# A change to a kernel

A Trainium2 kernel in Tile. Each change is traced through the code before it is run; then its result is given, and at the end why.

## The inputs

From the reference program:

~~~python
D_MODEL = 1024
BATCH = 1
SEQ = 1024
DEPTH = 1
GRID_W = 64
CTX_LEN = 256
H_A = 8
KV_A = 2
G_A = H_A // KV_A
DH_A = 64
WINDOW = 128
BLOCK = 128
BAND = BLOCK + 2 * WINDOW
H_B = 8
NOPE_B = 64
ROPE_B = 32
V_B = 64
Q_RANK = 384
KV_RANK = 256
MLA_SCALE = (NOPE_B + ROPE_B) ** -0.5
W_QA = H_A * DH_A
W_KA = KV_A * DH_A
W_VA = KV_A * DH_A
IN_WIDTHS = (W_QA, W_KA, W_VA, Q_RANK, KV_RANK, ROPE_B)
IN_DIM = sum(IN_WIDTHS)
SPLIT_POINTS = tuple(int(v) for v in np.cumsum(IN_WIDTHS)[:-1])
MIX_DIM = H_A * DH_A + H_B * V_B
N_EXPERTS = 16
CAP_FACTOR = 2
D_FF = 512
ROPE_BASE = 10000.0
EPS = 1e-6
kernel_name = "hybrid_swa_mla_ec_moe_dit"
_drawn_inputs = setup_inputs
def setup_inputs(seed: int = 0) -> dict:
    key = jax.random.key(seed)
    ks = jax.random.split(key, 20)
    f32 = jnp.float32
    L = DEPTH
    def nrm(k, shape, scale):
        return jax.random.normal(k, shape, f32) * scale
    return {
        "x": nrm(ks[0], (BATCH, SEQ, D_MODEL), 1.0),
        "c": nrm(ks[1], (BATCH, D_MODEL), 1.0),
        "ctx": nrm(ks[2], (BATCH, CTX_LEN, D_MODEL), 1.0),
        "c_ctx": nrm(ks[3], (D_MODEL,), 1.0),
        "w_mod": nrm(ks[4], (L, D_MODEL, 6 * D_MODEL), 0.5 * D_MODEL ** -0.5),
        "b_mod": nrm(ks[5], (L, 6 * D_MODEL), 0.01),
        "norm_attn": 1.0 + nrm(ks[6], (L, D_MODEL), 0.02),
        "norm_ffn": 1.0 + nrm(ks[7], (L, D_MODEL), 0.02),
        "w_in": nrm(ks[8], (L, D_MODEL, IN_DIM), D_MODEL ** -0.5),
        "sink": nrm(ks[9], (L, H_A), 0.5),
        "q_norm": 1.0 + nrm(ks[10], (L, Q_RANK), 0.02),
        "kv_norm": 1.0 + nrm(ks[11], (L, KV_RANK), 0.02),
        "w_q_up": nrm(ks[12], (L, Q_RANK, H_B * (NOPE_B + ROPE_B)), Q_RANK ** -0.5),
        "w_kv_up": nrm(ks[13], (L, KV_RANK, H_B * (NOPE_B + V_B)), KV_RANK ** -0.5),
        "w_out": nrm(ks[14], (L, MIX_DIM, D_MODEL), MIX_DIM ** -0.5),
        "w_router": nrm(ks[15], (L, D_MODEL, N_EXPERTS), D_MODEL ** -0.5),
        "w_gate": nrm(ks[16], (L, N_EXPERTS, D_MODEL, D_FF), D_MODEL ** -0.5),
        "w_up": nrm(ks[17], (L, N_EXPERTS, D_MODEL, D_FF), D_MODEL ** -0.5),
        "w_down": nrm(ks[18], (L, N_EXPERTS, D_FF, D_MODEL), D_FF ** -0.5),
        "norm_final": 1.0 + nrm(ks[19], (D_MODEL,), 0.02),
    }
def setup_inputs(seed=0):
    import zlib
    import numpy as np
    out = dict(_drawn_inputs(seed))
    spreads = {}
    factors = {'ctx': 3.433,
     'b_mod': 8.0,
     'norm_attn': 8.0,
     'norm_ffn': 8.0,
     'sink': 8.0,
     'q_norm': 8.0,
     'kv_norm': 8.0,
     'w_q_up': 3.516,
     'norm_final': 2.836}
    for name, (base, spread) in spreads.items():
        noise = np.random.default_rng([zlib.crc32(name.encode()), seed]).standard_normal(out[name].shape)
        drawn = base * np.exp(spread * noise) if base else spread * noise
        out[name] = __import__('jax').numpy.asarray(drawn.astype(out[name].dtype))
    for name, factor in factors.items():
        out[name] = (out[name] * factor).astype(out[name].dtype)
    return out
~~~

## The kernel

This version passes the check below. Parts that the changes do not touch are left out, as marked.

~~~python
from contextlib import ExitStack
import numpy as np
import concourse.bass as bass
import concourse.tile as tile
from concourse import mybir
from concourse._compat import with_exitstack
from concourse.masks import make_identity
F32 = mybir.dt.float32
F32R = mybir.dt.float32r
BF = mybir.dt.bfloat16
I32 = mybir.dt.int32
AF = mybir.ActivationFunctionType
OP = mybir.AluOpType
AX = mybir.AxisListType
PSUM = bass.MemoryType.PSUM
DRAM = bass.MemoryType.DRAM
D = 1024
S = 1024
CL = 256
NT = 8
NCT = 2
NK = NT + NCT
WIN = 1440
HA = 8
HB = 8
SC_A = 0.125
SC_B = 96 ** -0.5
NE = 16
# ... lines 29 to 32 left out
def f32(ap):
    return ap.bitcast(F32)
# ... lines 35 to 37 left out
def tile_backbone(ctx: ExitStack, tc, x, c, ctxt, c_ctx, w_mod, b_mod, norm_attn, norm_ffn, w_in,
# ... lines 39 to 47 left out
    class Pool:
        def __init__(self, name, side="left", space=None):
            kw = dict(name=name, bufs=1, side=side, reuse_waits="tile")
            if space is not None:
                kw["space"] = space
            self.g = tc.tile_pool(**kw)
            self.p = self.g.__enter__()
        def tile(self, shape, dt, name, bufs=1, tag=None):
            return self.p.tile(shape, dt, name=name, tag=tag or name, bufs=bufs)
        def close(self):
            self.g.__exit__(None, None, None)
# ... lines 59 to 62 left out
    def copy(eng, o, i, scale=None):
        if eng is act:
            if scale is None:
                act.activation(o, i, AF.Copy)
            else:
                act.activation(o, i, AF.Copy, scale=scale)
        else:
            eng.tensor_copy(o, i)
# ... lines 71 to 76 left out
    mixd = [dram.tile([D, 512], F32, f"mixd{i}") for i in range(2)]
    rcd = dram.tile([HA + HB, S], F32, "rcd")
    mrd = dram.tile([1, 2 * D], F32, "mrd")
    modd = dram.tile([4, D], F32, "modd")
    con = Pool("con")
    ident = con.tile([128, 128], F32, "ident")
    make_identity(nc, ident)
    identb = con.tile([128, 128], BF, "identb")
    dve.tensor_copy(identb, ident)
    vc = con.tile([128, 21], F32, "vc")
    cs = con.tile([128, 2, 8], F32, "cs")
    vr = con.tile([21, 128], F32, "vr")
    nc.sync.dma_start(out=vr[0:8], in_=c.rearrange("b (k p) -> (b k) p", p=128))
    nc.sync.dma_start(out=vr[8:16], in_=c_ctx.rearrange("(k p) -> k p", p=128))
    nc.sync.dma_start(out=vr[16:19], in_=q_norm.rearrange("l (k p) -> (l k) p", p=128))
# ... lines 92 to 98 stand in the diff
    pool.memset(neghalf, -0.5)
    def rstd_of(p, ss, n):
        r = p.tile([128, 1], F32, "rstd", bufs=4)
        pool.tensor_scalar(r, ss, 1.0 / n, EPS, op0=OP.mult, op1=OP.add)
        pool.tensor_tensor(out=r, in0=r, in1=neghalf, op=OP.pow)
# ... lines 104 to 109 left out
    p1a = Pool("p1a", side="right")
    p1c = Pool("p1c", side="right")
    cq = p1c.tile([128, NT, 384], F32, "cq")
    ra = p1c.tile([128, NT, 128], F32, "ra")
    qa = p1a.tile([128, NT, 512], F32, "qa")
    ka = p1a.tile([128, NK, 128], F32, "ka")
    va = p1a.tile([128, NK, 128], F32, "va")
    mq = p1a.tile([128, 3, 128], F32, "mq")
    mlr = p1b.tile([128, 2, 128], BF, "mlr")
    ph1 = Pool("ph1")
    shb = ph1.tile([128, D], F32, "shb")
    scb = ph1.tile([128, D], F32, "scb")
    ph1b = Pool("ph1b")
    wmp = Pool("wmp", side="right")
    psa = Pool("psa", space=PSUM)
    def bank(tag, shape=(128, 512)):
        return psa.tile(list(shape), F32, tag, bufs={"s": 3, "x": 2, "m": 3}[tag])
# ... lines 127 to 150 left out
        src = xr[t * 128:(t + 1) * 128] if t < NT else cr[(t - NT) * 128:(t - NT + 1) * 128]
# ... lines 152 to 159 left out
        act.activation(sjunk, xt, AF.Square, accum_out=ss)
# ... lines 161 to 192 left out
    def front(t, hs=None):
# ... lines 194 to 196 left out
        for sl in (slice(0, D),) if hs is None else [slice(512 * i, 512 * i + 512) for i in hs]:
# ... lines 198 to 203 left out
        hh, hl = hb[:, 0], hb[:, 1]
# ... lines 205 to 213 left out
        t1 = ph1b.tile([128, 512], F32, "rt1")[:, :nh * w]
# ... lines 215 to 226 left out
    ORDER = (0, 1, 2, 3, 4, 5, 6, 8, 9, 7)
# ... lines 228 to 248 left out
        pl = ph1b if lat and t != ORDER[-1] else p1b
        kt = t + NCT if lat else t - NT
        pk = ps[1] if lat else ps[0]
# ... lines 252 to 254 left out
        def first():
            act.activation(va[:, kt], pk[:, 128:256], AF.Copy)
            junk = ph1b.tile([128, 512], F32, "rt1") if lat else cjunk
            ss = pl.tile([128, 4], F32, "ss2", bufs=2)
            act.activation(junk[:, 0:256], pz[:, o:o + 256], AF.Square, accum_out=ss[:, 0:1])
            rs.append(rstd_of(pl, ss[:, 0:1], 256))
            if lat:
                act.activation(junk[:, 0:256], pk[:, 256:512], AF.Square, accum_out=ss[:, 1:2])
                act.activation(junk[:, 256:384], pz[:, 0:128], AF.Square, accum_out=ss[:, 2:3])
                pool.tensor_add(ss[:, 3:4], ss[:, 1:2], ss[:, 2:3])
                rs.append(rstd_of(pl, ss[:, 3:4], 384))
            else:
                act.activation(ka[:, kt], pk[:, 0:128], AF.Copy)
                act.activation(kr[:, kt], pz[:, 256:288], AF.Copy)
# ... lines 269 to 273 left out
        def ropes():
            if lat:
                rope(ka[:, kt].rearrange("p (h w) -> p h w", w=64),
                     pk[:, 0:128].rearrange("p (h w) -> p h w", w=64), ra[:, t], 64, 2, dve)
                rope(kr[:, kt].rearrange("p (h w) -> p h w", w=32),
                     pz[:, 384:416].rearrange("p (h w) -> p h w", w=32), rb[:, t], 32, 1, dve)
                rope(qa[:, t].rearrange("p (h w) -> p h w", w=64),
                     ps[0].rearrange("p (h w) -> p h w", w=64), ra[:, t], 64, 8, pool)
# ... lines 282 to 289 left out
    def win_split(k):
# ... lines 291 to 296 left out
        wil.append(l_)
    def late_consts():
        pool.memset(mq, 0.0)
        pool.affine_select(out=mq[:, 0], in_=mq[:, 0], pattern=[[1, 128]], compare_op=OP.is_ge, fill=NEG,
                           base=0, channel_multiplier=-1)
        pool.affine_select(out=mq[:, 2], in_=mq[:, 2], pattern=[[-1, 128]], compare_op=OP.is_ge, fill=NEG,
# ... lines 303 to 309 stand in the diff
    win_load(2)
    win_load(3)
    stats(0)
    mod_finish()
    wmp.close()
# ... lines 315 to 324 left out
    EV = {}
# ... lines 326 to 366 left out
    EV[1] = evac(1, ps01[1])
# ... lines 368 to 373 left out
    def swap():
        nc.sync.dma_start(out=scb, in_=mrd[0:1, D:].to_broadcast([128, D]))
        nc.sync.dma_start(out=shb, in_=mrd[0:1, 0:D].to_broadcast([128, D]))
    wqf = []
    def q_load():
        for k in range(3):
# ... lines 380 to 387 stand in the diff
    cq0 = []
    macc1 = ph1b.tile([128, 512], F32, "macc1")
    mbrow = qa[0:1, NT - 1, :]
# ... lines 391 to 416 left out
    def step(t, k):
# ... lines 418 to 425 left out
        if i + 1 == NK and k >= 5:
            cq0.append(cq_pe(0, k - 5))
    for t in ORDER[2:]:
        ps = proj((t,), lambda k, pss, t=t: step(t, k))[0]
        EV[t] = evac(t, ps)
    phw.close()
# ... lines 432 to 441 stand in the diff
        dve.scalar_tensor_tensor(cql[:, k, sl], pt, vc[:, 16 + k:17 + k], f32(cqh[:, k, sl]),
# ... lines 443 to 467 stand in the diff
            nc.sync.dma_start(out=r, in_=rcd[hh:hh + 1].to_broadcast([64, S]))
            st["r"] = r
        def s2():
            for hf in range(2):
                sl = slice(512 * hf, 512 * hf + 512)
                pool.tensor_mul(ou[0:64, sl], ou[0:64, sl], st["r"][:, sl])
# ... lines 474 to 491 stand in the diff
        def s1():
            pt = FB_[0]((64, 512))
            for j in range(4):
# ... lines 495 to 501 stand in the diff
            self.at = {}
            self.u = 0
        def add(self, u, f):
            self.at.setdefault(u, []).append(f)
        def run(self, units, emit_s, emit_pv, la):
            n = len(units)
            st = {}
            for u in range(n + la):
                self.u = u
                for f in self.at.pop(u, []):
                    f()
                if u < n:
                    st[u] = emit_s(u, units[u])
                if 1 <= u <= n:
                    st[u - 1][2]()
                if u >= la:
                    emit_pv(u - la, units[u - la], st.pop(u - la))
# ... lines 519 to 646 stand in the diff
                          start=(k == 0 and m == 0), stop=(k == 2 and m == 2))
        d3 = qb[:, t, g * 384:(g + 1) * 384].rearrange("p (h w) -> p h w", w=96)
        act.activation(d3, pq[:, :384].rearrange("p (h w) -> p h w", w=96), AF.Copy)
        r3 = d3[:, :, 64:96]
        t1 = ph2.tile([128, 4, 32], F32, "t1", bufs=2)
        t2 = ph2.tile([128, 4, 32], F32, "t2", bufs=2)
        pool.tensor_mul(t1, r3, rb[:, t, None, 0:32].to_broadcast([128, 4, 32]))
        v5 = lambda a: a.rearrange("p h (a c n) -> p h a c n", a=2, c=2)
        sn = rb[:, t, 32:64].rearrange("p (a c n) -> p a c n", a=2, c=2)
        for cc in range(2):
# ... lines 657 to 687 stand in the diff
            for j in range(2):
                pool.memset(macc[j], 0.0)
# ... lines 690 to 704 left out
        for k in range(8):
            R.add(u0 + du * k, lambda k=k: load(k))
            for j in range(2):
                R.add(u0 + du * k + (1 + j) * (du // 2) + du // 2, lambda j=j: accum(j))
        for j in range(2):
# ... lines 710 to 772 stand in the diff
        pt = bank("m")
        for t in range(t0, t1):
            pe.transpose(pt[:, (t - t0) * 128:(t - t0 + 1) * 128], ckv[:, t, k * 128:(k + 1) * 128], ident)
        act.activation(B2["cvh"][:, k, sl], pt[:, :n], AF.Copy, scale=vc[:, 19 + k:20 + k])
        dve.scalar_tensor_tensor(B2["cvl"][:, k, sl], pt[:, :n], vc[:, 19 + k:20 + k], f32(B2["cvh"][:, k, sl]),
                                 op0=OP.mult, op1=OP.subtract)
    def wkv_split(k, a):
# ... lines 780 to 840 stand in the diff
    for i in range(2):
        dve.tensor_copy(vh[i][:, :, 64], ones[:, 0:NK])
    QB = {}
    def prep_b(h):
        st = {}
        kh, kl, vv = khs[h % 2], kls[h % 2], vh[h % 2]
        steps = []
        def kprep():
            src = kn[:, h // 2]
# ... lines 850 to 857 left out
        def vprep():
            src = vb[:, :, h * 64:(h + 1) * 64]
            dve.tensor_copy(vv[:, :, 0:64], src)
            pool.tensor_sub(vv[:, :, 66:130], src, f32(vv[:, :, 0:64]))
        def alloc():
            st["q"] = pbq.tile([97, S], F32R, "qh", bufs=2)
            st["l"] = pbq.tile([96, S], F32R, "ql", bufs=2)
            QB[h] = (st["q"], st["l"], kh, kl, vv)
            st["m"] = pbq.tile([128, 8, 3], F32, "mx", bufs=2)
        def tr(b):
            pt = bank("m")
            for j in range(4):
                pe.transpose(pt[:96, j * 128:(j + 1) * 128], qb[:, 4 * b + j, h * 96:(h + 1) * 96], ident)
            sl = slice(b * 512, (b + 1) * 512)
            act.activation(st["q"][0:96, sl], pt[:96], AF.Copy)
            dve.tensor_sub(st["l"][:, sl], pt[:96], f32(st["q"][0:96, sl]))
# ... lines 874 to 878 left out
        def mxq(t):
            pm = bank("m").rearrange("p (a b) -> p a b", a=2)
# ... lines 881 to 884 left out
        def fin():
            nm = pbq.tile([128, 8], F32, "nm", bufs=2)
            dve.tensor_reduce(out=nm, in_=st["m"], axis=AX.X, op=OP.max, negate=True)
            st["nm"] = nm
        def fin2():
            nm = st["nm"]
            pt = bank("m")
            pe.transpose(pt[:8, :128], nm, ident)
            rr = pbq.tile([8, 128], F32R, "rr", bufs=2)
            act.activation(rr, pt[:8, :128], AF.Copy)
            pool.dma_start(out=st["q"][96:97, :], in_=rr)
        steps += [kprep, alloc, lambda: tr(0), lambda: tr(1)] + ([lambda: None] if h else [])
        for t in range(0, NT, 2):
            for tt in (t, t + 1):
                for j in range(2):
                    steps.append(lambda t=tt, j=j: mxp(t, j))
            steps.append(lambda t=t: mxq(t))
        steps.insert(13 if h else 12, vprep)
        steps += [lambda: None, fin] + ([lambda: None] * 3 if h else [None, None]) + [fin2]
        return steps
# ... lines 905 to 930 stand in the diff
    gab, shf, scf, gfb = (cst.tile([128, D], F32, n) for n in ("gab", "shf", "scf", "gfb"))
    pbt = Pool("pbt")
    PB[:] = [3, 5]
    for h in range(1, HB):
        steps = prep_b(h)
# ... lines 936 to 939 left out
    slots = [0, 1, 2, 3]
# ... lines 941 to 954 left out
    def early_load():
        qx = qbp.tile([128, NT, 768], F32R, "qb").rearrange("p a b -> p (a b)")
# ... lines 957 to 960 left out
        src = mixd[0].rearrange("(k p) t -> p k t", p=128)[:, 0:7, 0:256]
# ... lines 962 to 969 left out
    def s_b(u, un):
        h, hf, kc, first, last = un
        qh, ql, kh, kl, vv = QB[h]
        ps = bank("s")
        ks = slice(kc * 128, (kc + 1) * 128)
        qs = slice(hf * 512, (hf + 1) * 512)
# ... lines 976 to 982 stand in the diff
        ph, lo, _ = pp
        vv = QB[h][4]
        if first:
            xo[h, hf] = bank("x", (65, 512))
        xx = xo[h, hf]
        pe.matmul(xx, vv[:, kc, 0:65], ph, start=first, stop=False)
        pe.matmul(xx[0:64], vv[:, kc, 66:130], ph, start=False, stop=False)
        pe.matmul(xx, vv[:, kc, 0:65], lo, start=False, stop=last)
        if last:
            if hf == 0:
# ... lines 993 to 1002 stand in the diff
    pso = Pool("pso", space=PSUM)
    FB_[0] = lambda shape: pso.tile(list(shape), F32, "t", bufs=2)
    wow = [EQ["w"]]
    OS, MS = {}, {0: EQ["mx"]}
    def omm(t, k0, k1, ns=(0, 1)):
# ... lines 1008 to 1010 left out
        pp = OS[t]
        for k in range(k0, k1):
            for m, (a, b) in enumerate(((mh, 0), (mh, 1), (ml, 0))):
                for n in ns:
                    pe.matmul(pp[n], a[:, k], wow[k][b][:, n * 512:(n + 1) * 512],
                              start=(k == 0 and m == 0), stop=(k == 7 and m == 2))
    omm(0, 0, 1)
    for f in late_b:
# ... lines 1019 to 1024 stand in the diff
    mod = Pool("mod", side="right")
    affp = gfb[:, 0:256].rearrange("p (t e) -> p t e", e=32)
# ... lines 1027 to 1035 left out
    slot = mod.tile([128, CAP], F32, "slot")
    pool.iota(slot, pattern=[[1, CAP]], base=0, channel_multiplier=0, allow_small_or_imprecise_dtypes=True)
# ... lines 1038 to 1048 left out
    MX = {}
    def load_mix(g):
        m = po1.tile([128, 8, 256], F32, "mix") if g % 2 else EQ["m"]
        src = mixd[g // 2].rearrange("(k p) t -> p k t", p=128)[:, :, (g % 2) * 256:(g % 2) * 256 + 256]
# ... lines 1053 to 1070 left out
        sl = slice((t % 2) * 128, (t % 2) * 128 + 128)
# ... lines 1072 to 1075 left out
        m, _, src = MX[0]
        nc.sync.dma_start(out=m[:, 7:8], in_=src[:, 7:8])
    def msplit7():
        mh, ml, m, sl = MS[0]
# ... lines 1080 to 1100 left out
    def oev(t, ns=(0, 1)):
        last = t in (0, NT - 1)
        xt = MX[t // 2][1][t % 2]
        pp = OS[t]
# ... lines 1105 to 1118 left out
        last = t in (0, NT - 1)
# ... lines 1120 to 1131 left out
        pt = pso.tile([128, 512], F32, "t", bufs=2)
# ... lines 1133 to 1196 left out
        for _ in range(min(n, len(TK))):
            TK.pop(0)()
    PR = {}
# ... lines 1200 to 1206 left out
        pr = PR.pop(t)
        lg = po.tile([128, NE], F32, "lg", bufs=2)
        nm = po.tile([128, 2], F32, "nm", bufs=2)
        dve.tensor_reduce(out=nm[:, 0:1], in_=pr, axis=AX.X, op=OP.max, negate=True)
        act.activation(lg, pr, AF.Exp, bias=nm[:, 0:1], accum_out=nm[:, 1:2])
# ... lines 1212 to 1216 left out
        pt = pso.tile([128, 128], F32, "q", bufs=1)[:32 * n]
# ... lines 1218 to 1223 left out
    seq = []
# ... lines 1225 to 1234 left out
        st = stage()
# ... lines 1236 to 1251 left out
        hi, lo = W.pop(i)
# ... lines 1253 to 1330 left out
    pm = Pool("pm", side="right")
# ... lines 1332 to 1345 left out
    pp = psx.tile([128, NT, 2, NE], F32, "a", bufs=2)
    pe.matmul(pp, tri, ge, start=True, stop=False)
# ... lines 1348 to 1420 left out
        hh = GU.pop(e).rearrange("s (p k) -> s k p", k=4)
        pt = psx.tile([128, 512], F32, "t", bufs=2)
# ... lines 1423 to 1446 left out
        py = acc[e]
# ... lines 1448 to 1499 left out
    fin = {}
# ... lines 1501 to 1573 left out
        junk = cst.tile([128, D], F32, "gab")
        act.activation(junk, a, AF.Square, accum_out=ss)
# ... lines 1576 to 1603 left out
def kernel(**inputs):
# ... lines 1605 to 1608 left out
    def add(name, a):
        a = np.ascontiguousarray(a)
        arrays[f"in_{name}_dram"] = a
        args.append(nc.dram_tensor(f"in_{name}_dram", a.shape, mybir.dt.from_np(a.dtype),
                                   kind="ExternalInput").ap())
# ... lines 1614 to 1617 left out
    args.append(nc.dram_tensor("out_0_dram", (1, S, D), F32, kind="ExternalOutput").ap())
# ... lines 1619 to 1622 left out
~~~

## The check

Each version is built for the chip and then run in the instruction-level simulator with its race detector on. The run must end, and the outputs must be finite and agree with the reference within bounds. A version can fail by a data race, a semaphore race, a deadlock, NaN or inf, wrong values, a read of memory that it has not written, or a refusal by the build. The simulator fills memory that was never written with NaN and refuses most reads of bytes that still belong to an earlier tile. Tile gives a tile its slot at its first write; tiles of one tag take their slots in the order in which the code first writes them, while other ready work may be reordered; a deadlock over slots is found when the kernel is built. The race detector takes semaphore waits and drains, with what follows from them, as order. Queue order serves between TensorE's matmuls and transposes, except in the row-tile case below; on another engine it does not order a compute instruction's write after an earlier compute instruction's read, whatever the distance. It also counts as data races, when nothing orders them, two engines on one PSUM bank and 32-partition quadrant, reads included; two matmuls from different row tiles of one tiling mode into one bank and quadrant; and two Pool instructions in which different Q7 cores both read or both write the same 16 partitions, the cores being counted from each operand's start partition. A wait on an engine's compute instruction covers its earlier compute instructions. Most reads of SBUF or PSUM bytes last written under another tensor's name are refused, padding included.

## Change 1, to the kernel above

~~~diff
--- before.py
+++ after.py
@@ -92,7 +92,8 @@
     nc.sync.dma_start(out=vr[19:21], in_=kv_norm.rearrange("l (k p) -> (l k) p", p=128))
     sinkb = con.tile([128, HA], F32, "sinkb")
     nc.sync.dma_start(out=sinkb, in_=row(sink, 0, HA, 128))
-    sink8 = con.tile([128, HA], F32, "sink8")
+    nsink8 = con.tile([128, HA], F32, "nsink8")
+    sinkp = con.tile([128, 2], F32, "sinkp")
     ones = con.tile([128, 128], F32, "ones")
     dve.memset(ones, 1.0)
     neghalf = con.tile([128, 1], F32, "neghalf")
@@ -303,7 +304,10 @@
                            base=0, channel_multiplier=1)
         dve.tensor_copy(mlr[:, 0], mq[:, 2])
         dve.tensor_copy(mlr[:, 1], mq[:, 0])
-        dve.tensor_scalar(sink8, sinkb, 1.0 / SC_A, None, op0=OP.mult)
+        dve.tensor_scalar(nsink8, sinkb, -1.0 / SC_A, None, op0=OP.mult)
+        for h in range(HA):
+            pt_ = slice(32 * (h % 4), 32 * (h % 4) + 32)
+            pool.tensor_copy(sinkp[pt_, h // 4:h // 4 + 1], sinkb[pt_, h:h + 1])
     win_load(0)
     win_load(1)
     load_x(1)
@@ -380,8 +384,8 @@
             w = ph1b.tile([128, 768], F32, "wqf", bufs=BIG, tag="big")
             nc.sync.dma_start(out=w, in_=w_q_up.rearrange("l (k p) e -> p (l k) e", p=128)[:, k])
             wqf.append(w)
-    def cq_pe(b, k):
-        pt = bank("x" if b else "s")
+    def cq_pe(b, k, tag="s"):
+        pt = bank(tag)
         for j in range(4):
             pe.transpose(pt[:, j * 128:(j + 1) * 128], cq[:, 4 * b + j, k * 128:(k + 1) * 128], ident)
         return pt
@@ -432,10 +436,24 @@
     ph2 = Pool("ph2", side="right")
     wqh = ph2.tile([128, 3, 768], F32R, "wqh")
     wql = ph2.tile([128, 3, 768], F32R, "wql")
-    cqh = ph2.tile([128, 3, S], F32R, "cqh")
-    cql = ph2.tile([128, 3, S], F32R, "cql")
     for k in range(3):
         split(act, dve, wqh[:, k], wql[:, k], wqf[k])
+    first, last_scaled, ropes = EV[t]
+    first()
+    ropes()
+    ph1b.close()
+    ph1.close()
+    qbp = Pool("qbp")
+    qb = qbp.tile([128, NT, 768], F32, "qb")
+    pbk = Pool("pbk")
+    lx = pbk.tile([128, 4 * NK * 128], F32R, "kn")
+    hx = pbk.tile([128, NK * 512], F32R, "vb")
+    cql, cqh = (y[:, 0:3 * S].rearrange("p (k t) -> p k t", k=3) for y in (lx, hx))
+    pk = Pool("pk")
+    kst = [lx[:, 3 * S:3 * S + NK * 128], pk.tile([128, NK * 128], F32R, "ks1")]
+    k1t = [hx[0:65, 3 * S:3 * S + NK * 128], pk.tile([65, NK * 128], F32R, "k11")]
+    vah = pk.tile([128, NK, 2, 130], F32R, "vah")
+    vas = va.rearrange("p t (g d) -> p t g d", g=2)
     def cq_split(b, k, pt):
         sl = slice(512 * b, 512 * b + 512)
         act.activation(cqh[:, k, sl], pt, AF.Copy, scale=vc[:, 16 + k:17 + k])
@@ -443,25 +461,15 @@
                                  op0=OP.mult, op1=OP.subtract)
     for k in range(3):
         cq_split(0, k, cq0[k])
-    first, last_scaled, ropes = EV[t]
-    first()
-    ropes()
-    ph1b.close()
-    ph1.close()
-    qbp = Pool("qbp")
-    qb = qbp.tile([128, NT, 768], F32, "qb")
-    pk = Pool("pk")
-    def finish_steps(pl, h, ou, e8):
+    def finish_steps(pl, h, ou):
         st = {}
-        hh = h if e8 is not None else HA + h
+        hh = HA + h
         def s0():
             l8 = pl.tile([128, 8], F32, "l8", bufs=3)
             nc.scalar.dma_start(out=l8, in_=ou[64:65, :])
             st["l"] = l8
         def s1():
             l8 = st["l"]
-            if e8 is not None:
-                dve.tensor_add(l8, l8, e8)
             dve.reciprocal(l8, l8)
             nc.sync.dma_start(out=rcd[hh:hh + 1].rearrange("a (p j) -> (a p) j", j=8), in_=l8)
             r = pl.tile([64, S], F32, "rbc", bufs=1)
@@ -474,18 +482,16 @@
                 nc.sync.dma_start(out=mixd[hf][hh * 64:(hh + 1) * 64, :], in_=ou[0:64, sl])
         return list(zip((1, 6, 13), (s0, s1, s2)))
     FB_ = [lambda shape: bank("m", shape)]
-    def finish_fast(pl, h, ou, hf, e8):
+    def finish_fast(pl, ou, o, e4, put):
         st = {}
-        hh = h if e8 is not None else HA + h
-        o = 512 * hf
         def s0():
             pt = FB_[0]((128, 4))
             for j in range(4):
                 pe.matmul(pt[:, j:j + 1], ou[64:65, o + j * 128:o + (j + 1) * 128], ones[64:65, 0:1],
                           start=True, stop=True)
             st["l"] = pl.tile([128, 4], F32, "lf", bufs=2)
-            if e8 is not None:
-                dve.tensor_add(st["l"], pt, e8[:, 4 * hf:4 * hf + 4])
+            if e4 is not None:
+                dve.tensor_add(st["l"], pt, e4())
                 dve.reciprocal(st["l"], st["l"])
             else:
                 dve.reciprocal(st["l"], pt)
@@ -495,7 +501,7 @@
                 pe.matmul(pt[:, j * 128:(j + 1) * 128], st["l"][:, j:j + 1].to_broadcast([128, 64]), ident,
                           start=True, stop=True)
             dve.tensor_mul(ou[0:64, o:o + 512], ou[0:64, o:o + 512], pt)
-            nc.sync.dma_start(out=mixd[hf][hh * 64:(hh + 1) * 64, :], in_=ou[0:64, o:o + 512])
+            put()
         return list(zip((2, 3), (s0, s1)))
     class Runner:
         def __init__(self):
@@ -519,128 +525,29 @@
             late = [f for u in sorted(self.at) for f in self.at[u]]
             self.at = {}
             return late
-    DA = 0
-    PB = [3, 5]
-    def softmax_parts(pl, ps, n, scale):
-        pf = pl.tile([128, 512], F32, "pf", bufs=PB[0])
+    PB = [2, 4]
+    def softmax_parts(pl, ps, scale, keep=False):
+        pf = ps if keep else pl.tile([128, 512], F32, "pf", bufs=PB[0])
         ph = pl.tile([128, 512], F32R, "ph", bufs=PB[1])
         lo = pl.tile([128, 512], F32R, "pl", bufs=PB[1])
-        act.activation(ph[:, :n], ps[:, :n], AF.Exp, scale=scale)
-        act.activation(pf[:, :n], ps[:, :n], AF.Exp, scale=scale)
+        act.activation(ph, ps, AF.Exp, scale=scale)
+        act.activation(pf, ps, AF.Exp, scale=scale)
         return pf, ph, lo
-    kst = [pk.tile([128, NK * 128], F32R, f"ks{g}") for g in range(2)]
-    k1t = [pk.tile([65, NK * 128], F32R, f"k1{g}") for g in range(2)]
-    vah = pk.tile([128, NK, 2, 130], F32R, "vah")
-    vas = va.rearrange("p t (g d) -> p t g d", g=2)
     def va_prep(t0, t1):
         dve.tensor_copy(vah[:, t0:t1, :, 0:64], vas[:, t0:t1])
         pool.tensor_sub(vah[:, t0:t1, :, 66:130], vas[:, t0:t1], f32(vah[:, t0:t1, :, 0:64]))
-    KG = ((0, 2), (2, 6), (6, 10))
     def ka_prep(g, t0, t1):
         n = (t1 - t0) * 128
         pt = bank("m")
         for t in range(t0, t1):
-            pe.transpose(pt[:, (t - t0) * 128:(t - t0 + 1) * 128], ka[:, t], ident)
+            pe.transpose(pt[0:64, (t - t0) * 128:(t - t0 + 1) * 128], ka[:, t, 64 * g:64 * g + 64], ident)
         sl = slice(t0 * 128, t1 * 128)
-        pg, other = slice(64 * g, 64 * g + 64), slice(64 - 64 * g, 128 - 64 * g)
-        act.activation(kst[g][pg, sl], pt[pg, :n], AF.Copy)
-        if g:
-            dve.tensor_copy(kst[g][other, sl], f32(kst[g][pg, sl]))
-        dve.tensor_sub(kst[g][64:128, sl], pt[pg, :n], f32(kst[g][pg, sl]))
-    def k1_prep(g):
-        act.activation(k1t[g][0:64, :], f32(kst[g][0:64, :]), AF.Copy)
-        act.activation(k1t[g][64:65, :], ones[0:1, 0:1].to_broadcast([1, NK * 128]), AF.Copy)
-    QA, E8 = {}, {}
-    FK, FB = 2, 5
-    B2U = 0
-    def prep_a(pair):
-        g = pair // 2
-        hs = (2 * pair, 2 * pair + 1)
-        steps = []
-        q2, ql, mx, nm = {}, {}, {}, {}
-        def alloc():
-            for h in hs:
-                q2[h] = pk.tile([128, S], F32R, "q2", bufs=4)
-                ql[h] = pk.tile([65, S], F32R, "ql", bufs=4)
-                QA[h] = (q2[h], ql[h])
-                mx[h] = pk.tile([128, 8, 2], F32, "mx", bufs=4)
-            nm["v"] = pk.tile([128, 16], F32, "nm", bufs=2)
-        steps.append(alloc)
-        pts = {}
-        def tr(b):
-            pt = pts[b] = bank("m")
-            for j in range(4):
-                pe.transpose(pt[:, j * 128:(j + 1) * 128],
-                             qa[:, 4 * b + j, pair * 128:(pair + 1) * 128], ident)
-            act.activation(q2[hs[0]][0:64, b * 512:(b + 1) * 512], pt[0:64], AF.Copy)
-        def tr2(b):
-            act.activation(q2[hs[1]][64:128, b * 512:(b + 1) * 512], pts[b][64:128], AF.Copy)
-        def tr3(b):
-            pt = pts.pop(b)
-            sl = slice(b * 512, (b + 1) * 512)
-            for i, h in enumerate(hs):
-                u, v = slice(64 * i, 64 * i + 64), slice(64 - 64 * i, 128 - 64 * i)
-                dve.tensor_sub(ql[h][0:64, sl], pt[u], f32(q2[h][u, sl]))
-                copy(dve if pair else act, q2[h][v, sl], f32(q2[h][u, sl]))
-        steps += [lambda: tr(0), lambda: tr2(0), lambda: tr3(0), lambda: tr(1), lambda: tr2(1), lambda: tr3(1), lambda: None]
-        def mxc(h, t):
-            pm = bank("m").rearrange("p (a b) -> p a b", a=2)
-            for j in range(2):
-                pe.matmul(pm[:, j], q2[h][0:64, (t + j) * 128:(t + j + 1) * 128], kst[g][0:64, 0:256],
-                          start=True, stop=True)
-            dve.tensor_reduce(out=mx[h][:, t:t + 2, 0], in_=pm, axis=AX.X, op=OP.max)
-        def mxb(h, t):
-            j0, j1 = max(t - 1, 0), min(t + 2, NT)
-            n = (j1 - j0) * 128
-            pm = bank("m")
-            pe.matmul(pm[:, :n], q2[h][0:64, t * 128:(t + 1) * 128],
-                      kst[g][0:64, (NCT + j0) * 128:(NCT + j1) * 128], start=True, stop=True)
-            junk = pk.tile([128, 384], F32, "mjunk")
-            mo = j0 - (t - 1)
-            dve.tensor_tensor_reduce(out=junk[:, :n], in0=pm[:, :n],
-                                     in1=mq[:, mo:mo + (j1 - j0)].rearrange("p a b -> p (a b)"),
-                                     scale=1.0, scalar=-3e38, op0=OP.add, op1=OP.max,
-                                     accum_out=mx[h][:, t, 1:2])
-        for h in hs:
-            for t in range(0, NT, 2):
-                steps.append(lambda h=h, t=t: (mxc(h, t), mxb(h, t)))
-                steps.append(lambda h=h, t=t: mxb(h, t + 1))
-        def fin():
-            for i, h in enumerate(hs):
-                v = nm["v"][:, 8 * i:8 * i + 8]
-                dve.tensor_max(v, mx[h][:, :, 0], mx[h][:, :, 1])
-                dve.tensor_scalar(v, v, sink8[:, h:h + 1], -1.0, op0=OP.max, op1=OP.mult)
-        def fin2():
-            pt = bank("m")
-            pe.transpose(pt[:16, :128], nm["v"], ident)
-            rr = pk.tile([16, 128], F32R, "rr", bufs=2)
-            act.activation(rr, pt[:16, :128], AF.Copy)
-            for i, h in enumerate(hs):
-                pool.dma_start(out=ql[h][64:65, :], in_=rr[8 * i:8 * i + 8, :])
-                E8[h] = pk.tile([128, 8], F32, "e8", bufs=6)
-                if h < HA - 1:
-                    nc.sync.dma_start(out=E8[h], in_=f32(rr[8 * i:8 * i + 8, :]))
-        def fin3():
-            for h in hs:
-                src = E8[h] if h < HA - 1 else nm["v"][:, 8:16]
-                act.activation(E8[h], src, AF.Exp, scale=SC_A, bias=sinkb[:, h:h + 1])
-        steps += [fin, lambda: None, fin2, lambda: None, lambda: None, fin3]
-        return steps
-    units = []
-    for h in range(HA):
-        for hf in range(2):
-            lst = [(0, 512 * hf, 512 * hf + 512, None)]
-            for j in range(NT):
-                b0, b1 = max(j - 1, 4 * hf), min(j + 1, 4 * hf + 3)
-                if b0 <= b1:
-                    lst.append((NCT + j, b0 * 128, (b1 + 1) * 128, j))
-            lst.append((1, 512 * hf, 512 * hf + 512, None))
-            for i, (kc, q0, q1, j) in enumerate(lst):
-                units.append((h, hf, kc, q0, q1, j, i == 0, i == len(lst) - 1))
-    R = Runner()
-    per_pair = len(units) // 4
-    def q_up(t, g):
-        pq = bank("s")
+        act.activation(kst[g][0:64, sl], pt[0:64, :n], AF.Copy)
+        dve.tensor_sub(kst[g][64:128, sl], pt[0:64, :n], f32(kst[g][0:64, sl]))
+        act.activation(k1t[g][0:64, sl], f32(kst[g][0:64, sl]), AF.Copy)
+        act.activation(k1t[g][64:65, sl], ones[0:1, 0:1].to_broadcast([1, n]), AF.Copy)
+    def q_up(t, g, tag="m"):
+        pq = bank(tag)
         for k in range(3):
             for m, (st, mv) in enumerate(((cqh, wqh), (cqh, wql), (cql, wqh))):
                 pe.matmul(pq[:, :384], st[:, k, t * 128:(t + 1) * 128], mv[:, k, g * 384:(g + 1) * 384],
@@ -657,31 +564,135 @@
             pool.tensor_mul(v5(t2)[:, :, :, cc], v5(r3)[:, :, :, 1 - cc],
                             sn[:, None, :, cc].to_broadcast([128, 4, 2, 8]))
         pool.tensor_add(r3, t1, t2)
-    sa = prep_a(0)
-    Q = [lambda t=t, g=g: q_up(t, g) for t in range(NT) for g in range(2)]
-    KA = [lambda t0=t0, t1=t1: ka_prep(0, t0, t1) for t0, t1 in KG]
-    for f in (sa[0], Q[0], KA[0], KA[1], Q[1], last_scaled, sa[1], Q[2], sa[2], sa[3], KA[2], Q[3], sa[4], Q[4], sa[5], sa[6]):
-        f()
-    sa = sa[7:]
-    fill = Q[5:]
-    for i in range(3):
-        fill.insert(2 * i, lambda k=i: cq_split(1, k, cq_pe(1, k)))
-    fill.insert(8, lambda: dve.tensor_copy(vah[:, :, :, 64], ones[:, 0:2 * NK].rearrange("p (a b) -> p a b", b=2)))
-    for i, t in enumerate((0, 5)):
-        fill.insert(7 + 2 * i, lambda t=t: va_prep(t, t + 5))
-    fill.insert(10, lambda: k1_prep(0))
-    late_ = [lambda t0=t0, t1=t1: ka_prep(1, t0, t1) for t0, t1 in KG] + [lambda: k1_prep(1)]
-    for i, f in enumerate(late_):
-        fill.insert(len(fill) - 3 + i, f)
-    seq = []
-    nf, ns = len(fill) - FK, len(sa)
-    for i in range(max(nf, ns)):
-        seq += fill[i * nf // ns:(i + 1) * nf // ns] if i < ns else []
-        seq += sa[i:i + 1]
-    for f in seq + fill[nf:]:
-        f()
-    ph2.close()
-    p1c.close()
+    pa = Pool("pa")
+    BL = [(g, b) for g in range(2) for b in range(NT)]
+    QA, E4, NM, U0 = {}, {}, {}, {}
+    units = []
+    for i, (g, b) in enumerate(BL):
+        U0[i] = len(units)
+        ch = [(0, None)] + [(NCT + j, {1: 0, 0: None, -1: 1}[b - j]) for j in range(max(b - 1, 0), min(b + 2, NT))]
+        ch.append((1, None))
+        for n, (kc, m) in enumerate(ch):
+            units.append((i, kc, m, n == 0, n == len(ch) - 1))
+    HALF = U0[NT]
+    R = Runner()
+    def prep_blk(i):
+        g, b = BL[i]
+        st = {}
+        def tr():
+            st["q"] = q2 = pa.tile([128, 512], F32R, "q2", bufs=3)
+            st["l"] = pa.tile([65, 512], F32R, "ql", bufs=3)
+            st["x"] = pa.tile([128, 4, 2], F32, "mx", bufs=3)
+            QA[i] = (q2, st["l"])
+            pt = st["p"] = bank("m")
+            for j in range(4):
+                h = 4 * g + j
+                pe.transpose(pt[0:64, j * 128:(j + 1) * 128], qa[:, b, h * 64:(h + 1) * 64], ident)
+            act.activation(q2[0:64], pt[0:64], AF.Copy)
+        def low():
+            dve.tensor_copy(st["q"][64:128], f32(st["q"][0:64]))
+            dve.tensor_sub(st["l"][0:64], st.pop("p")[0:64], f32(st["q"][0:64]))
+        def mxc(a):
+            pm = bank("m").rearrange("p (a b) -> p a b", a=2)
+            for j in range(2):
+                pe.matmul(pm[:, j], st["q"][:, (2 * a + j) * 128:(2 * a + j + 1) * 128], kst[g][:, 0:256],
+                          start=True, stop=True)
+            dve.tensor_reduce(out=st["x"][:, 2 * a:2 * a + 2, 0], in_=pm, axis=AX.X, op=OP.max)
+        def mxb(j):
+            j0, j1 = max(b - 1, 0), min(b + 2, NT)
+            n = (j1 - j0) * 128
+            pm = bank("m")
+            pe.matmul(pm[:, :n], st["q"][:, j * 128:(j + 1) * 128],
+                      kst[g][:, (NCT + j0) * 128:(NCT + j1) * 128], start=True, stop=True)
+            junk = pa.tile([128, 384], F32, "mjunk")
+            mo = j0 - (b - 1)
+            dve.tensor_tensor_reduce(out=junk[:, :n], in0=pm[:, :n],
+                                     in1=mq[:, mo:mo + (j1 - j0)].rearrange("p a b -> p (a b)"),
+                                     scale=1.0, scalar=-3e38, op0=OP.add, op1=OP.max,
+                                     accum_out=st["x"][:, j, 1:2])
+        def fin():
+            v = pa.tile([128, 4], F32, "mv", bufs=2)
+            st["n"] = nm = pa.tile([128, 4], F32R, "nm", bufs=3)
+            dve.tensor_max(v, st["x"][:, :, 0], st["x"][:, :, 1])
+            dve.scalar_tensor_tensor(nm, v, -1.0, nsink8[:, 4 * g:4 * g + 4], op0=OP.mult, op1=OP.min)
+        def fin2():
+            pt = bank("m")
+            pe.transpose(pt[:4, :128], f32(st["n"]), ident)
+            rr = pa.tile([4, 128], F32R, "rr", bufs=2)
+            act.activation(rr, pt[:4, :128], AF.Copy)
+            nc.sync.dma_start(out=f32(st["l"][64:65, :]), in_=f32(rr))
+            if i == len(BL) - 1:
+                NM[i] = st["n"]
+            else:
+                E4[i] = pa.tile([128, 4], F32, "e4", bufs=4)
+                nc.sync.dma_start(out=E4[i], in_=f32(rr))
+        def fin3():
+            if i < len(BL) - 1:
+                act.activation(E4[i], E4[i], AF.Exp, scale=SC_A, bias=sinkp[:, g:g + 1])
+        return [tr, low, lambda: mxc(0), lambda: mxb(0), lambda: mxb(1), lambda: mxc(1), lambda: mxb(2),
+                lambda: mxb(3), fin, fin2, lambda: None, fin3]
+    def blk_out(i, ou):
+        g, b = BL[i]
+        c0 = (b % 4) * 128
+        nc.sync.dma_start(out=mixd[b // 4][256 * g:256 * g + 256, c0:c0 + 128].rearrange("(j d) t -> d j t", j=4),
+                          in_=ou[0:64].rearrange("d (j t) -> d j t", j=4))
+    def blk_finish(i, ou):
+        st = {}
+        dr_ = rcd[i // 2:i // 2 + 1, (i % 2) * 512:(i % 2) * 512 + 512]
+        def s0():
+            st["l"] = pa.tile([128, 4], F32, "l4", bufs=3)
+            nc.scalar.dma_start(out=st["l"], in_=ou[64:65, :])
+        def s1():
+            dve.tensor_add(st["l"], st["l"], E4.pop(i))
+            dve.reciprocal(st["l"], st["l"])
+            nc.sync.dma_start(out=dr_.rearrange("a (p j) -> (a p) j", j=4), in_=st["l"])
+            st["r"] = pa.tile([64, 512], F32, "rbc", bufs=1)
+            nc.sync.dma_start(out=st["r"], in_=dr_.to_broadcast([64, 512]))
+        def s2():
+            pool.tensor_mul(ou[0:64], ou[0:64], st["r"])
+            blk_out(i, ou)
+        return list(zip((1, 3, 6), (s0, s1, s2)))
+    xo = {}
+    OU = {}
+    def s_a(u, un):
+        i, kc, m, first, last = un
+        g = BL[i][0]
+        q2, ql = QA[i]
+        ps = bank("s")
+        ks = slice(kc * 128, (kc + 1) * 128)
+        pe.matmul(ps, kst[g][:, ks], q2, start=True, stop=False)
+        pe.matmul(ps, k1t[g][:, ks], ql, start=False, stop=m is None)
+        if m is not None:
+            pe.matmul(ps.rearrange("p (a b) -> p a b", a=4), identb, mlr[:, m, None, :].to_broadcast([128, 4, 128]),
+                      start=False, stop=True)
+        on_dve = u % 2 == 1 or u >= len(units) - 3
+        pf, ph, lo = softmax_parts(pa, ps, SC_A, on_dve)
+        return ph, lo, lambda: (dve if on_dve else pool).tensor_sub(lo, pf, f32(ph))
+    def pv_a(u, un, pp):
+        i, kc, m, first, last = un
+        g = BL[i][0]
+        ph, lo, _ = pp
+        if first:
+            xo["a"] = bank("x", (65, 512))
+        xx = xo["a"]
+        pe.matmul(xx, vah[:, kc, g, 0:65], ph, start=first, stop=False)
+        pe.matmul(xx[0:64], vah[:, kc, g, 66:130], ph, start=False, stop=False)
+        pe.matmul(xx, vah[:, kc, g, 0:65], lo, start=False, stop=last)
+        if last:
+            ou = pa.tile([65, 512], F32, "ou", bufs=3)
+            act.activation(ou, xx, AF.Copy)
+            if i == len(BL) - 1:
+                def e4():
+                    e = pa.tile([128, 4], F32, "e4", bufs=4)
+                    dve.scalar_tensor_tensor(e, f32(NM[i]), SC_A, sinkb[:, 4 * g:4 * g + 4], op0=OP.mult, op1=OP.add)
+                    act.activation(e, e, AF.Exp)
+                    return e
+                e = e4()
+                steps = finish_fast(pa, ou, 0, lambda: e, lambda: blk_out(i, ou))
+            else:
+                steps = blk_finish(i, ou)
+            for d, f in steps:
+                R.add(R.u + d, f)
     def mod_rest(jj, macc, wtile, u0, du):
         pend = []
         def init():
@@ -710,63 +721,18 @@
             for n in range(2):
                 R.add(u0 + 9 * du + 2 + 2 * (2 * j + n), lambda j=j, n=n: red(j, n))
             R.add(u0 + 9 * du + 10 + 2 * j, lambda j=j: nc.sync.dma_start(out=modd[jj + j:jj + j + 1, :], in_=macc[j][0:1]))
-    pa = Pool("pa")
-    for pr in range(1, 4):
-        steps = prep_a(pr)
-        base = (pr - 1) * per_pair
-        for i, f in enumerate(steps):
-            R.add(max(base - 2, 1) + i * (per_pair - 2) // len(steps), f)
-    xo = {}
-    OU = {}
-    def s_a(u, un):
-        h, hf, kc, q0, q1, j, first, last = un
-        g = h // 4
-        q2, ql = QA[h]
-        n = q1 - q0
-        ps = bank("s")
-        ks = slice(kc * 128, (kc + 1) * 128)
-        masks = []
-        if j is not None:
-            for m, b in ((0, j + 1), (1, j - 1)):
-                if q0 <= b * 128 < q1:
-                    masks.append((m, b * 128 - q0))
-        pe.matmul(ps[:, :n], kst[g][:, ks], q2[:, q0:q1], start=True, stop=False)
-        pe.matmul(ps[:, :n], k1t[g][:, ks], ql[:, q0:q1], start=False, stop=not masks)
-        for i, (m, o) in enumerate(masks):
-            pe.matmul(ps[:, o:o + 128], identb, mlr[:, m], start=False, stop=i == len(masks) - 1)
-        pf, ph, lo = softmax_parts(pa, ps, n, SC_A)
-        return ph, lo, lambda: (dve if u % 2 or u >= 3 * per_pair + DA else pool).tensor_sub(lo[:, :n], pf[:, :n], f32(ph[:, :n]))
-    def pv_a(u, un, pp):
-        h, hf, kc, q0, q1, j, first, last = un
-        g = h // 4
-        ph, lo, _ = pp
-        n = q1 - q0
-        if first:
-            xo[h, hf] = bank("x", (65, 512))
-        xx = xo[h, hf]
-        o = q0 - 512 * hf
-        pe.matmul(xx[:, o:o + n], vah[:, kc, g, 0:65], ph[:, :n], start=first, stop=False)
-        pe.matmul(xx[0:64, o:o + n], vah[:, kc, g, 66:130], ph[:, :n], start=False, stop=False)
-        pe.matmul(xx[:, o:o + n], vah[:, kc, g, 0:65], lo[:, :n], start=False, stop=last)
-        if last:
-            if hf == 0:
-                OU[h] = pa.tile([65, S], F32, "ou", bufs=2)
-            act.activation(OU[h][:, 512 * hf:512 * hf + 512], xx, AF.Copy)
-            if h == HA - 1:
-                for d, f in finish_fast(pa, h, OU[h], hf, E8[h]):
-                    R.add(R.u + d, f)
-            elif hf == 1:
-                for d, f in (finish_steps(pa, h, OU[h], E8[h])):
-                    R.add(R.u + d, f)
     TG = ((0, 4), (4, 8), (8, 10))
     B2 = {}
     def open_b2():
-        p1a.close()
-        B2["p"] = ph2 = Pool("ph2b", side="right")
-        B2["w"] = pa.tile([128, 2, D], F32, "wm2")
+        ph2.close()
+        p1c.close()
+        B2["p"] = p = Pool("ph2b", side="right")
+        B2["kn"] = pbk.tile([128, 4, NK * 128], F32, "kn")
+        B2["vb"] = pbk.tile([128, NK, 512], F32, "vb")
+        B2["w"] = B2["vb"][:, 6:10].rearrange("p (k a) e -> p k (a e)", k=2)
         nc.sync.dma_start(out=B2["w"], in_=w_kv_up.rearrange("l (k p) e -> p (l k) e", p=128))
         for n, w in (("cvh", NK * 128), ("cvl", NK * 128), ("wkh", 512), ("wkl", 512), ("wvh", 512), ("wvl", 512)):
-            B2[n] = ph2.tile([128, 2, w], F32R, n)
+            B2[n] = p.tile([128, 2, w], F32R, n)
     def ckv_trans(t0, t1, k):
         n = (t1 - t0) * 128
         sl = slice(t0 * 128, t1 * 128)
@@ -780,61 +746,75 @@
         w4 = B2["w"][:, k].rearrange("p (h a d) -> p h a d", a=2, d=64)
         v3 = lambda x: x[:, k].rearrange("p (h d) -> p h d", d=64)
         split(act, dve, v3(B2["wvh" if a else "wkh"]), v3(B2["wvl" if a else "wkl"]), w4[:, :, a])
-    R.add(3 * per_pair + B2U, open_b2)
-    fill = [lambda k=k, g=g: ckv_trans(*g, k) for g in TG for k in range(2)]
-    fill += [lambda k=k, a=a: wkv_split(k, a) for a in range(2) for k in range(2)]
-    for i, f in enumerate(fill):
-        R.add(3 * per_pair + B2U + 2 + i * (per_pair - B2U - 4) // len(fill), f)
     def kr_pe(t0, t1):
         pt = bank("s")
         for t in range(t0, t1):
             pe.transpose(pt[:32, (t - t0) * 128:(t - t0 + 1) * 128], kr[:, t], ident)
         return pt
-    late = R.run(units, s_a, pv_a, 4)
-    cvh, cvl, wkh, wkl, wvh, wvl = (B2[n] for n in ("cvh", "cvl", "wkh", "wkl", "wvh", "wvl"))
-    def kn_pe(pr, t0, t1, tag):
+    def kn_mm(pr, t0, t1):
         n = (t1 - t0) * 128
         sl = slice(t0 * 128, t1 * 128)
-        pt = bank(tag)
+        pt = bank("m")
         for k in range(2):
-            for m, (st, mv) in enumerate(((wkh, cvh), (wkl, cvh), (wkh, cvl))):
-                pe.matmul(pt[:, :n], st[:, k, pr * 128:(pr + 1) * 128], mv[:, k, sl],
+            for m, (st, mv) in enumerate((("wkh", "cvh"), ("wkl", "cvh"), ("wkh", "cvl"))):
+                pe.matmul(pt[:, :n], B2[st][:, k, pr * 128:(pr + 1) * 128], B2[mv][:, k, sl],
                           start=(k == 0 and m == 0), stop=(k == 1 and m == 2))
-        return pt
+        act.activation(B2["kn"][:, pr, sl], pt[:, :n], AF.Copy)
+    def v_mm(t):
+        pt = bank("m")
+        for k in range(2):
+            for m, (st, mv) in enumerate((("cvh", "wvh"), ("cvh", "wvl"), ("cvl", "wvh"))):
+                pe.matmul(pt, B2[st][:, k, t * 128:(t + 1) * 128], B2[mv][:, k], start=(k == 0 and m == 0),
+                          stop=(k == 1 and m == 2))
+        act.copy(B2["vb"][:, t], pt)
+    Q = [lambda t=t, g=g: q_up(t, g) for t in range(NT) for g in range(2)]
+    CQ1 = [lambda k=k: cq_split(1, k, cq_pe(1, k, "m")) for k in range(3)]
+    p0, p1 = prep_blk(0), prep_blk(1)
+    NQP = 6
+    pre = [Q[0], lambda: ka_prep(0, 0, 4), p0[0], Q[1], lambda: va_prep(0, 5), p0[1], p0[2], p0[3], Q[2], p0[4], p0[5],
+           p0[6], Q[3], p0[7], p0[8], p1[0], lambda: ka_prep(0, 4, 8), p1[1], p0[9], Q[4],
+           lambda: dve.tensor_copy(vah[:, :, :, 64], ones[:, 0:2 * NK].rearrange("p (a b) -> p a b", b=2)),
+           p1[2], p1[3], last_scaled, p1[4], Q[5], p1[5], p0[11], p1[6]]
+    for f in pre:
+        f()
+    for j, f in enumerate(p1[7:]):
+        R.add(j, f)
+    for i in range(2, len(BL)):
+        steps = prep_blk(i)
+        for j, f in enumerate(steps):
+            R.add(max(U0[i] - len(steps) + j, 1), f)
+    fill1 = [lambda: va_prep(5, 10), lambda: ka_prep(0, 8, 10), *CQ1, *Q[6:], *(lambda t0=t0: ka_prep(1, t0, min(t0 + 4, NK)) for t0 in (0, 4, 8))]
+    for i, f in enumerate(fill1):
+        R.add(1 + i * (HALF - 8) // len(fill1), f)
+    KV = [lambda k=k, g=g: ckv_trans(*g, k) for g in TG for k in range(2)]
+    for n, f in enumerate((lambda k=k, a=a: wkv_split(k, a)) for a in range(2) for k in range(2)):
+        KV.insert(2 + 2 * n if n < 2 else 5 + n, f)
+    KV += [lambda pr=pr, g=g: kn_mm(pr, *g) for pr in range(1) for g in TG]
+    KV += [lambda t=t: v_mm(t) for t in range(NK)]
+    KV += [lambda pr=pr, g=g: kn_mm(pr, *g) for pr in range(1, 4) for g in TG]
+    NKV = 22
+    R.add(HALF, open_b2)
+    for i in range(NKV):
+        R.add(HALF + 3 + i * (len(units) - HALF - 5) // NKV, KV[i])
+    KV = KV[NKV:]
+    late = R.run(units, s_a, pv_a, 3)
     krt = [kr_pe(*g) for g in TG]
-    late[0]()
-    kn0 = [kn_pe(0, *TG[0], "x")]
-    for f in late[1:]:
+    for f in late:
         f()
-    kn0.append(kn_pe(0, *TG[1], "m"))
+        KV.pop(0)()
     pa.close()
     pk.close()
-    pbk = Pool("pbk")
-    kn = pbk.tile([128, 4, NK * 128], F32, "kn")
-    vb = pbk.tile([128, NK, 512], F32, "vb")
-    khs = [pbk.tile([97, NK * 128], F32R, f"kh{i}") for i in range(2)]
-    kls = [pbk.tile([96, NK * 128], F32R, f"kl{i}") for i in range(2)]
+    kn, vb = B2["kn"], B2["vb"]
+    pbk2 = Pool("pbk2")
+    khs = [pbk2.tile([97, NK * 128], F32R, f"kh{i}") for i in range(2)]
+    kls = [pbk2.tile([96, NK * 128], F32R, f"kl{i}") for i in range(2)]
     pbq = Pool("pbq")
     def kr_copy():
         act.copy(khs[1][64:96, :], f32(khs[0][64:96, :]))
         act.copy(kls[1][64:96, :], f32(kls[0][64:96, :]))
-    def kn_ev(pr, t0, t1, pt):
-        act.activation(kn[:, pr, t0 * 128:t1 * 128], pt[:, :(t1 - t0) * 128], AF.Copy)
-    def kn_mm(pr, t0, t1):
-        kn_ev(pr, t0, t1, kn_pe(pr, t0, t1, "s"))
-    def v_mm(t):
-        pt = bank("x")
-        for k in range(2):
-            for m, (st, mv) in enumerate(((cvh, wvh), (cvh, wvl), (cvl, wvh))):
-                pe.matmul(pt, st[:, k, t * 128:(t + 1) * 128], mv[:, k], start=(k == 0 and m == 0),
-                          stop=(k == 1 and m == 2))
-        (act.copy if t % 2 else dve.tensor_copy)(vb[:, t], pt)
     for (t0, t1), pt in zip(TG, krt):
         sl = slice(t0 * 128, t1 * 128)
         split(act, dve, khs[0][64:96, sl], kls[0][64:96, sl], pt[:32, :(t1 - t0) * 128])
-    for g, pt in zip(TG, kn0):
-        kn_ev(0, *g, pt)
-    kn_mm(0, *TG[2])
     for q in range(2):
         dve.tensor_copy(khs[q][96:97, :], ones[0:1, 0:1].to_broadcast([1, NK * 128]))
     vh = [pbq.tile([128, NK, 130], F32R, f"vh{i}") for i in range(2)]
@@ -905,26 +885,22 @@
     units = [(h, hf, kc, kc == 0, kc == NK - 1) for h in range(HB) for hf in range(2) for kc in range(NK)]
     per = 2 * NK
     sb = prep_b(0)
-    fill = [lambda t=t: v_mm(t) for t in range(NK)]
-    fill += [lambda pr=pr, g=g: kn_mm(pr, *g) for pr in range(1, 4) for g in TG]
-    fill.insert(8, kr_copy)
     vp = sb.pop(12)
+    kr_copy()
     for f in sb[:4]:
         f()
-        fill.pop(0)()
+        if KV:
+            KV.pop(0)()
     sb = sb[4:]
-    while sb or fill:
-        if fill and (len(fill) > FB or not sb):
-            fill.pop(0)()
-        if sb:
-            f = sb.pop(0)
-            if f is None:
-                if fill:
-                    fill.pop(0)()
-            else:
-                f()
+    nkv, nsb = len(KV), len(sb)
+    for i, f in enumerate(sb):
+        while len(KV) > nkv - (i + 1) * nkv // nsb:
+            KV.pop(0)()
+        if f is not None:
+            f()
     vp()
     B2["p"].close()
+    p1a.close()
     p1b.close()
     wms = Pool("wms", side="right")
     cst = Pool("cst", side="right")
@@ -976,7 +952,7 @@
         pe.matmul(ps, kh[:, ks], qh[:, qs], start=True, stop=False)
         pe.matmul(ps, kh[0:96, ks], ql[:, qs], start=False, stop=False)
         pe.matmul(ps, kl[:, ks], qh[0:96, qs], start=False, stop=True)
-        pf, ph, lo = softmax_parts(pbt, ps, 512, SC_B)
+        pf, ph, lo = softmax_parts(pbt, ps, SC_B)
         return ph, lo, lambda: (pool if u % 2 and u < len(units) - 8 else dve).tensor_sub(lo, pf, f32(ph))
     def pv_b(u, un, pp):
         h, hf, kc, first, last = un
@@ -993,10 +969,12 @@
                 OU[h] = pbt.tile([65, S], F32, "ou", bufs=2)
             act.activation(OU[h][:, 512 * hf:512 * hf + 512], xx, AF.Copy)
             if h == HB - 1:
-                for d, f in finish_fast(pbt, h, OU[h], hf, None):
+                hh, o, ou = HA + h, 512 * hf, OU[h]
+                put = lambda: nc.sync.dma_start(out=mixd[hf][hh * 64:(hh + 1) * 64, :], in_=ou[0:64, o:o + 512])
+                for d, f in finish_fast(pbt, ou, o, None, put):
                     R.add(R.u + d, f)
             elif hf == 1:
-                for d, f in (finish_steps(pbt, h, OU[h], None)):
+                for d, f in finish_steps(pbt, h, OU[h]):
                     R.add(R.u + d, f)
     late_b = R.run(units, s_b, pv_b, 4)
     psa.close()
@@ -1019,6 +997,7 @@
         f()
     pbt.close()
     pbq.close()
+    pbk2.close()
     pbk.close()
     wms2 = Pool("wms2", side="right")
     slots[:0] = [4, 5]
~~~

### Trace

**Step 1. Inventory.**
- Constants: `sink8` becomes `nsink8`. New `sinkp` [128,2] is filled by eight Pool copies at start partitions 0/32/64/96.
- `cq_pe` takes a tag.
- `cqh`, `cql`, `kst[0]` and `k1t[0]` become views of `pbk` tiles with tags "vb" and "kn". `cq_split` moves below `ph1b.close()`.
- `finish_steps` and `finish_fast` get new signatures. `PB` is [2, 4], and `softmax_parts` may keep `pf` in PSUM.
- `ka_prep` and `q_up` change. `prep_a` becomes `prep_blk`: 16 blocks of 4 heads × 128 queries.
- `open_b2` closes `ph2` and `p1c`, and re-tiles "kn" and "vb". KV work moves into the runner.
- Phase B: `pbk2`, late `p1a.close()`, new `put`.

**Step 2. `sinkp` values.** `rr` [4,128] is flattened into `E4` [128,4], so partition p holds head p//32. The copies put `sinkb[:, h]` on partitions 32(h%4)..+31, column h//4. Head 4g + p//32 is the one that `bias=sinkp[:, g:g+1]` needs. Every partition of both columns is written.

**Step 3. `sinkp` on Pool.** Is each copy clean beside its Pool neighbours? `pool.tensor_copy(sinkp[pt_, ...], sinkb[pt_, h:h + 1])` at h=1 starts at partition 32 for input and output. Counted from the operand's start, core 0 handles 32..47 and core 1 handles 48..63. At h=3 core 0 handles 96..111. The last trip, h=7, repeats h=3 in column 1.

The preceding Pool instruction is `pool.affine_select(out=mq[:, 2], in_=mq[:, 2], ...)`, start 0 over 128 partitions, where core 2 reads and writes 32..47. Core 0 of the h=1 copy reads and writes those same 16 partitions. The check counts that pair as a data race unless something orders it.

**Step 4. Can a wait order that pair?** The copy reads `sinkb`, loaded by a sync DMA, and writes fresh `sinkp`. Neither touches `mq`. `dve.tensor_copy(mlr[:, 0], mq[:, 2])` makes DVE wait on Pool, but Pool does not wait on DVE before the copy. The Trainium skill's GPSIMD reference says consecutive Pool instructions are no barrier between Q7 cores: each core proceeds when its own share is done, and a semaphore wait is needed where one reads partitions that a different core wrote in the preceding one. The h=0 copy adds no order either; its partitions are separate.

Reordering offers little escape. Other Pool work nearby, such as `rstd_of` with start 0 and 128 partitions, has the same core layout as `affine_select`. The other printed Pool compute operands start at partition 0, for example `ou[0:64]`. The suspicion stays open as a fault.

**Step 5. Maxima and signs.** `nm = min(-v, -sink/SC_A)` is minus the maximum of both. For the last block `f32(NM[i]) * SC_A + sinkb` followed by Exp is the same denominator term in [token, head] layout. It agrees.

**Step 6. DMA into `ql`.** `nc.sync.dma_start(out=f32(st["l"][64:65, :]), in_=f32(rr))` has float32 on both sides, so it is no cast and is legal on HWDGE. The bytes were already rounded by the ACT write to `rr`. Whether the builder wants an F32R-typed writer before the matmul, the Trainium skill does not say; this is a residual risk.

**Step 7. Units.** Blocks b=0 and 7 have 4 units, the others 5, giving 38 per group. HALF=38, total 76. Block 0 reads kc 0,2,3,1. Block 1 adds 4, block 2 adds 5. `va_prep(0,5)` is in `pre`, and `va_prep(5,10)` runs at u=1, before block 2's units from 9. `ka_prep(0,8,10)` runs at u=2, before block 5's prep at 24-12=12. The masks b-j=1→0 and -1→1 match the old b=j+1 and b=j-1.

**Step 8. `q2` slots.** With bufs=3, is block 3's write at u=2 a cycle? It needs block 0's slot, whose last reads are units 2 and 3. Those need "s" banks, ready data and `pf`/`ph`/`pl` slots. Block 3 holds one of three "m" banks meanwhile. Ready work can pass it, so no cycle follows. Block 4 at u=7 waits for unit 8 in the same way.

**Step 9. Reused "kn" and "vb".** `fill1` has 18 entries, the last at 1+17·30//18=29. `k1t[0]` and `kst[0]` are last read at unit 37. `open_b2` comes at 38. `lx` uses 3072+1280=4352 of 5120 columns. `B2["w"]` is `vb[:, 6:10]`, split at KV indices 2, 4, 7 and 8; `v_mm(6)` is index 19. Every row of the new tiles is written before B reads it.

**Step 10. Space at the peak, bytes.** Left: 24576+20480+20480+5120+5120+10400=86176, plus `pa` 44064. Right: `p1a` 28160, `p1c` 16384, `ph2` 20480. Sum 195264 of about 212,800. That leaves about 17,500 for `con` (at least 2080) and `p1b` (at least 14300 of inferred contents). The `p1b` allocations are left out, so the total cannot be finished. `ph2b` is 36864, equal to `p1c`+`ph2`.

**Step 11. Softmax and tail.** With `keep`, ACT reads `ps` into `ph`, overwrites `ps` in FP32, and DVE subtracts one PSUM and one SBUF operand: legal. Late steps number 3; KV goes 32-22=10, then 7, then 3 after `sb[:4]`, then 0. Pools close as `pbt`, `pbq`, `pbk2`, `pbk`, last-in first-out.

**Step 12. Weighing.** Indexing, slots and values hold. The build risks, in steps 6 and 10, rest on unseen lines or an unstated check. The likely fault that printed lines suggest is the `sinkp` copies at partitions 32, 64 and 96, which put different Q7 cores on partitions that neighbouring full-width Pool instructions use, with no data dependency between. The forecast is a data race reported near `late_consts`.

Verdict before the run: it fails with a data race (chance of passing: 36 in 100).

### Result

The version deadlocked.

~~~text
DeadlockException: Deadlock detected!
Tile q2_2866 (needed by I-2874, InstActivation from kernel.py::591) is waiting for a slot of tag 'q2' (without tag= or offset=, a tile's tag is its name) of pool 'pa' (bufs=3); all of that tag's slots are held by q2_2392, q2_2562, q2_2731.
Tile m_2904 (needed by I-2905, InstMatmult from kernel.py::543) is waiting for a slot of tag 'm' (without tag= or offset=, a tile's tag is its name) of pool 'psa' (bufs=3); all of that tag's slots are held by m_2869, m_2875, m_2898.
If the tiles on a line above must be live at the same time, raise bufs= for their tag or give some of them another tag.
  line 1598, in kernel: with tile.TileContext(nc) as tc:
~~~

## Trying a fix

`q2_2866` is block 8's tile. `tr` runs at `U0[8] - 12` = 26, and `q2` is held by blocks 5, 6 and 7; block 5's last read is unit 28. `m_2869` holds its transposes for I-2874. By recount `m_2875` is `ka_prep(1, 0, 4)`, `m_2898` block 7's `mxc(1)` and `m_2904` `ka_prep(1, 4, 8)`. All are traced before unit 27. With I-2874 waiting, the later ACT and DVE work that would free these banks, and the later PE reads of `q2_2392`, likely stay behind it. The prep formula set this off; blocks 9 and 10 start before blocks 6 and 7 end too. Tracing `tr` from `U0[i - 2]` puts every old read first and needs no fourth buffer, which step 10's space may not hold. Separately, the second edit moves step 3's suspected `sinkp` copies to DVE.

~~~diff
--- before.py
+++ after.py
@@ -308,5 +308,5 @@
         for h in range(HA):
             pt_ = slice(32 * (h % 4), 32 * (h % 4) + 32)
-            pool.tensor_copy(sinkp[pt_, h // 4:h // 4 + 1], sinkb[pt_, h:h + 1])
+            dve.tensor_copy(sinkp[pt_, h // 4:h // 4 + 1], sinkb[pt_, h:h + 1])
     win_load(0)
     win_load(1)
@@ -783,5 +783,5 @@
         steps = prep_blk(i)
         for j, f in enumerate(steps):
-            R.add(max(U0[i] - len(steps) + j, 1), f)
+            R.add(max(U0[i] - len(steps) + j, U0[i - 2], 1), f)
     fill1 = [lambda: va_prep(5, 10), lambda: ka_prep(0, 8, 10), *CQ1, *Q[6:], *(lambda t0=t0: ka_prep(1, t0, min(t0 + 4, NK)) for t0 in (0, 4, 8))]
     for i, f in enumerate(fill1):
~~~

Block i now takes `q2` and `ql` only after block i - 3's last unit has been traced, so three slots suffice. At most five steps of one block share one unit, as block 2 already did, and `fin2` and `fin3` keep their units. No space is added. The remaining risks are faults that the deadlock hid: a race elsewhere, the float32 DMA into `ql`, or another slot wait in the second half. A pass is somewhat more likely than not. Chance of passing: 66 in 100.

The patched version passed the check.

The pass confirms that starting block i no earlier than `U0[i - 2]` removes the build deadlock; the patched version was not run on a chip. It cures the fault and gives up prefetch distance: from block 3 on, `tr` moves from twelve units ahead to eight to ten. Each of those blocks had started before the block three earlier ended. Moving the `sinkp` copies to DVE was not tested alone.

## Why change 1 failed

The check's statement says that Tile fixes the order of first writes within a tag and finds slot deadlocks at build. Unless another slot of the tag comes free, a first write placed ahead of the old tile's last reads is safe only if those reads do not depend on work behind it. Before the change, `q2` had four slots, the first copies for heads 5 and 7 came with just one read of heads 1 and 3 still to be traced, that of the same unit, and every `ka_prep` ran before the runner.

On a chip. The build stops while the instructions are being ordered, so no program exists and nothing reaches a chip.

The trace in hindsight. Step 8 went wrong. It asked the right question but closed on "Ready work can pass it, so no cycle follows", and tried only blocks 3 and 4, which overlap two remaining units each. "Block 3 holds one of three "m" banks meanwhile" did not count the other `m` users or test whether same-engine work gets past the stuck copy.

The printed formula gives `tr` units 2, 7, 12, 17, 22, 26 for blocks 3 to 8. At 26 three reads remain, and `fill1` entries 15 and 16, counted from 0, put two `ka_prep(1, ...)` calls at units 26 and 27. Step 7 placed only the first two entries and step 9 only the last; both missed these. Step 12's "Indexing, slots and values hold" carried the error of step 8 into the verdict.

Steps 3, 4 and 12 forecast a race at the `sinkp` copies. The failing version stopped in the build, and the patched version makes those copies on DVE. Its pass neither confirms nor refutes the suspicion about Pool.

To carry over. When prefetch into a rotating tag is scheduled by unit offset, compare each tile's first write with the last read of the tile `bufs` earlier, for every block including shorter ones. Where the write comes first, count every user of the bank it holds until that read, and do not assume later work on the stuck engine passes it.
